# A change to a kernel

A Trainium2 kernel in raw Bass for eight cores. Each change is traced through the code before it is run; then its result is given, and at the end why.

## The inputs

From the reference program:

~~~python
D_MODEL = 1024
BATCH = 1
SEQ = 1024
DEPTH = 1
CHUNK = 64
CONV_DIM = 512
CONV_GROUPS = 8
CONV_WIDTH = 31
N_HEADS = 8
N_KV_HEADS = 2
HEAD_DIM = 64
GQA = N_HEADS // N_KV_HEADS
Q_DIM = N_HEADS * HEAD_DIM
KV_DIM = N_KV_HEADS * HEAD_DIM
MIX_DIM = CONV_DIM + Q_DIM
IN_DIM = 2 * CONV_DIM + Q_DIM + 2 * KV_DIM
WINDOW = 128
WINDOW_CHUNKS = WINDOW // CHUNK
BAND = WINDOW_CHUNKS * CHUNK
D_FF = 2816
N_SUB = 3
RES_WEIGHTS = (0.5, 1.0, 0.5)
EPS = 1e-6
NEG_INF = -1e30
kernel_name = "hymba_conformer_swa_sink_alibi_macaron"
_drawn_inputs = setup_inputs
def setup_inputs(seed: int = 0) -> dict:
    key = jax.random.key(seed)
    ks = jax.random.split(key, 20)
    f32 = jnp.float32
    def nrm(k, shape, fan_in):
        return jax.random.normal(k, shape, f32) * (fan_in ** -0.5)
    return {
        "x": jax.random.normal(ks[0], (BATCH, SEQ, D_MODEL), f32),
        "c": jax.random.normal(ks[1], (BATCH, D_MODEL), f32),
        "ada_w": nrm(ks[2], (DEPTH, D_MODEL, 3 * N_SUB * D_MODEL), D_MODEL),
        "ada_b": 0.01 * jax.random.normal(ks[3], (DEPTH, 3 * N_SUB * D_MODEL), f32),
        "norm_pre": 1.0 + 0.01 * jax.random.normal(ks[4], (DEPTH, N_SUB, D_MODEL), f32),
        "norm_post": 1.0 + 0.01 * jax.random.normal(ks[5], (DEPTH, N_SUB, D_MODEL), f32),
        "ffn1_w_gate": nrm(ks[6], (DEPTH, D_MODEL, D_FF), D_MODEL),
        "ffn1_w_up": nrm(ks[7], (DEPTH, D_MODEL, D_FF), D_MODEL),
        "ffn1_w_down": nrm(ks[8], (DEPTH, D_FF, D_MODEL), D_FF),
        "ffn2_w_gate": nrm(ks[9], (DEPTH, D_MODEL, D_FF), D_MODEL),
        "ffn2_w_up": nrm(ks[10], (DEPTH, D_MODEL, D_FF), D_MODEL),
        "ffn2_w_down": nrm(ks[11], (DEPTH, D_FF, D_MODEL), D_FF),
        "mix_w_in": nrm(ks[12], (DEPTH, D_MODEL, IN_DIM), D_MODEL),
        "conv_w": nrm(ks[13], (DEPTH, CONV_WIDTH, 1, CONV_DIM), CONV_WIDTH),
        "conv_b": 0.01 * jax.random.normal(ks[14], (DEPTH, CONV_DIM), f32),
        "conv_ln_g": 1.0 + 0.01 * jax.random.normal(ks[15], (DEPTH, CONV_DIM), f32),
        "conv_ln_b": 0.01 * jax.random.normal(ks[16], (DEPTH, CONV_DIM), f32),
        "attn_sinks": jax.random.normal(ks[17], (DEPTH, N_HEADS), f32),
        "mix_w_out": nrm(ks[18], (DEPTH, MIX_DIM, D_MODEL), MIX_DIM),
    }
def setup_inputs(seed=0):
    import zlib
    import numpy as np
    out = dict(_drawn_inputs(seed))
    spreads = {}
    factors = {'ada_b': 4.024,
     'norm_pre': 7.872,
     'norm_post': 8.0,
     'conv_b': 64.0,
     'conv_ln_g': 64.0,
     'conv_ln_b': 64.0,
     'attn_sinks': 8.0}
    for name, (base, spread) in spreads.items():
        noise = np.random.default_rng([zlib.crc32(name.encode()), seed]).standard_normal(out[name].shape)
        drawn = base * np.exp(spread * noise) if base else spread * noise
        out[name] = __import__('jax').numpy.asarray(drawn.astype(out[name].dtype))
    for name, factor in factors.items():
        out[name] = (out[name] * factor).astype(out[name].dtype)
    return out
~~~

## The kernel

This version passes the check below. Parts that the changes do not touch are left out, as marked.

~~~python
import numpy as np
import concourse.bass as bass
import concourse.mybir as mybir
from contextlib import ExitStack
from concourse.bass_utils import run_bass_kernel_spmd
F32, F32R = mybir.dt.float32, mybir.dt.float32r
ALU, ACT, AX = mybir.AluOpType, mybir.ActivationFunctionType, mybir.AxisListType
N_CORES = 8
P = 128
SEQ, D = 1024, 1024
KT = D // P
OWN = SEQ // N_CORES
CH = 64
HALO = CH
# ... lines 15 to 17 left out
CONV, TAPS = 512, 31
CT = CONV // P
NH, HD = 8, 64
EPS = 1e-6
RES = (0.5, 1.0, 0.5)
NEG = -1e30
NM = 9
BLK = 2048
RAW = 8
WS = 5
TOK = (HALO + OWN, HALO + OWN, OWN)
ADAB, NPRE, NPOST = 0, NM * KT, NM * KT + 3 * KT
# ... lines 30 to 34 left out
NCOLS = CCOL + KT
TILES = [(t, j) for j in range(CT) for t in "ba"] + [("k", 0), ("v", 0)] + [("q", g) for g in range(4)]
NT = len(TILES)
# ... lines 38 to 44 stand in the diff
def spread(blocks, steps):
    return [[b for n, b in enumerate(blocks) if n * steps // len(blocks) == i] for i in range(steps)]
def unit_steps(f):
    todo = unit_blocks(0, f)
# ... lines 49 to 54 left out
def unit_blocks(w, f):
    if w:
        return [("g2", f + 1, half) for half in range(2) if f + 1 < NU] + [("dn", 1, f)]
    todo = []
    if f + 3 < NF + 2:
        todo += [("gu", f + 3) if f + 3 < NF else ("in", f + 3 - NF)]
    return todo if f else [("gu", 2)] + todo
# ... lines 62 to 64 left out
ADA2 = ada_blocks(6, 7)
ADA0 = ada_blocks(0, 1)
ADA1 = [[]] * ADA1_AT + spread(ada_blocks(2, 3, 4), NF - 3 - ADA1_AT) + [ADA2[:1], ADA2[1:2], []]
GATE1, GATE_2 = ada_blocks(5), ada_blocks(8)
MIX_SPLIT = [("in", n) for n in range(4, NT // 2)] + [("out", 0)]
# ... lines 70 to 88 stand in the diff
def build_program():
    nc = bass.Bass("TRN2", target_bir_lowering=False)
    def ext(name, shape, kind="ExternalInput"):
# ... lines 92 to 98 stand in the diff
    y_d = ext("y", [OWN, D], "ExternalOutput")
    ctx = ExitStack()
    def sb(name, shape, dt=F32):
        return ctx.enter_context(nc.sbuf_tensor(name, shape, dt))
    def sem(name):
        return ctx.enter_context(nc.semaphore(name))
    with ctx:
# ... lines 106 to 110 left out
        work = sb("work", [P, 3 * D])
        xn = work[:, 0:D]
        ybuf, sbuf_s = work[:, D:2 * D], work[:, 2 * D:3 * D]
        tapd = work[:, :].rearrange("p (n k) -> p n k", n=DIAGS)
# ... lines 115 to 121 stand in the diff
        th, sg, a_f = sb("th", [P, 2 * P]), sb("sg", [P, 2 * P]), sb("a_f", [P, 2 * P])
        hf_buf = sb("hf_buf", [P, 2 * 2 * TOK[0]])
        hf = hf_buf[:, :].rearrange("p (n t) -> p n t", n=2)
        tB = sb("tB", [P, 2, TOK[0]])
# ... lines 126 to 134 left out
        ident, ones, fold = sb("ident", [P, P]), sb("ones", [P, P]), sb("fold", [P, HALO])
        cols = sb("cols_sb", [P, NCOLS])
        modacc, modcol = sb("modacc", [P, NM, KT]), sb("modcol", [P, NM, KT])
# ... lines 138 to 146 left out
        pgu = ctx.enter_context(nc.psum_tensor("pgu", [P, 4 * 512], F32))
        py = ctx.enter_context(nc.psum_tensor("py", [P, D], F32))
        ph = ctx.enter_context(nc.psum_tensor("ph", [P, D], F32))
# ... lines 150 to 153 left out
        T = TOK[0]
# ... lines 155 to 161 left out
        tap_col = cols[:, TAPC:TAPC + TAPS * CT].rearrange("p (t c) -> p t c", c=CT)
        convb_col = cols[:, CONVB:CONVB + CT]
        sink_col, valid = cols[:, SINK:SINK + NH], cols[:, VALID:VALID + 1]
# ... lines 165 to 177 stand in the diff
        t_mm, h_hi_r, h_lo_r = sem("t_mm"), sem("h_hi_r"), sem("h_lo_r")
        gate_mm, up_mm, g2_mm, down_mm = sem("gate_mm"), sem("up_mm"), sem("g2_mm"), sem("down_mm")
        halo_mm, py_mm = sem("halo_mm"), sem("py_mm")
        half_r, mean0_r = sem("half_r"), sem("mean0_r")
        gB_r, uB_r, th_r = sem("gB_r"), sem("uB_r"), sem("th_r")
        g_sum, sg_r, u_sum, a_r = sem("g_sum"), sem("sg_r"), sem("u_sum"), sem("a_r")
        th2_r, sg2_r, a2_r, a2_mm, act2_hi_r, act2_lo_r = (
            sem("th2_r"), sem("sg2_r"), sem("a2_r"), sem("a2_mm"), sem("act2_hi_r"), sem("act2_lo_r"))
        gdiag_r, gb_mm, gb_r = sem("gdiag_r"), sem("gb_mm"), sem("gb_r")
        yh_r, fold_mm = sem("yh_r"), sem("fold_mm")
# ... lines 188 to 194 stand in the diff
        pT_mm, pTa_r, pTv_r, o_mm = sem("pT_mm"), sem("pTa_r"), sem("pTv_r"), sem("o_mm")
        o_hi_r, o_lo_r = sem("o_hi_r"), sem("o_lo_r")
        mean_mm, cen_r, sq_r, var_mm = sem("mean_mm"), sem("cen_r"), sem("sq_r"), sem("var_mm")
        lroot_r, yn_r, lth_r, lf_r, c_hi_r, c_lo_r = sem("lroot_r"), sem("yn_r"), sem("lth_r"), sem("lf_r"), sem("c_hi_r"), sem("c_lo_r")
        out_mm, laf_r = sem("out_mm"), sem("laf_r")
        act_self, dve_self, pool_self = sem("act_self"), sem("dve_self"), sem("pool_self")
        class Chain:
            def __init__(self, eng, s):
                self.eng, self.s, self.n = eng, s, 0
            def __call__(self, ins):
                self.n += 1
                ins.then_inc(self.s, 1)
                self.eng.wait_ge(self.s, self.n)
            def mark(self, ins):
                self.n += 1
                ins.then_inc(self.s, 1)
# ... lines 211 to 217 left out
        def raw_at(b):
            n = AT[b]
            return raw[:, n % RAW, :], raw_in[n % RAW], 16 * (n // RAW + 1)
# ... lines 221 to 232 left out
        def split_at(b):
            return WN[b] + 1 + min(WN[b] + 1, len(HALVED))
# ... lines 235 to 241 stand in the diff
        @block.sync
# ... lines 243 to 256 stand in the diff
                            sp.wait_ge(ada_used, 2 * (DVE_ADAS.index(old) + 1))
                    elif old[:2] == ("dn", 0):
                        sp.wait_ge(*used(old))
# ... lines 260 to 267 stand in the diff
                    sp.dma_start(x_own[:, :], x_own_d).then_inc(x_in, 16)
                    sp.dma_start(x_halo[0:HALO, :], x_halo_d).then_inc(xh_in, 16)
            for n in range(2):
                d = slice(n * D // 2, (n + 1) * D // 2)
                sp.wait_ge(x1_r, 3 + n)
                sp.dma_start(y_d[:, d], x_own[:, d]).then_inc(y_out, 16)
            sp.wait_ge(y_out, 32)
        @block.gpsimd
        def _(pool):
            one = Chain(pool, pool_self)
            pool.memset(ones[:, :], 1.0)
# ... lines 279 to 284 stand in the diff
            pool.wait_ge(const_r, 1)
            for n in range(4):
                for hh in range(2):
                    one(pool.memset(slopes[CH * hh:CH * (hh + 1), n:n + 1], -(2.0 ** (-8.0 * (2 * n + hh + 1) / NH))))
# ... lines 289 to 292 left out
            def tap_diags(first, end):
                for n in range(first, end):
# ... lines 295 to 299 left out
                    if n >= DIAGS:
                        pool.wait_ge(tap_mm, n - DIAGS + 1)
                    nc.gpsimd.tensor_scalar(tapd[:, n % DIAGS, :], ident[:, :], tap_of(n), None, ALU.mult).then_inc(tapp_r, 1)
# ... lines 303 to 309 left out
        def _(a):
            one = Chain(a, act_self)
            act_fn = nc.scalar.activation
            def split_hi(b, first=0, end=BLK):
                src, landed, count = raw_at(b)
                a.wait_ge(landed, count)
                if WN[b] >= WS:
                    a.wait_ge(*used(WEIGHTS[WN[b] - WS]))
                act_fn(split_of(b)[0][:, first:end], src[:, first:end], ACT.Copy).then_inc(hi_r, 1)
            def sum_sq(n, src, col, rows, done):
                total = ssq[0:rows, n, col:col + 1]
                one(act_fn(sbuf_s[0:rows, :], src, ACT.Square, accum_out=total))
                act_fn(root[0:rows, n, col:col + 1], total, ACT.Sqrt, bias=eps_col[0:rows, :],
                       scale=1.0 / D).then_inc(done, 1)
            loads = iter(range(8))
# ... lines 325 to 330 stand in the diff
            def pre_norm(s, b=None):
                if s == 0:
                    a.wait_ge(const_r, 1)
                    a.wait_ge(x_in, 16)
                else:
                    a.wait_ge(x1_r, s)
# ... lines 337 to 343 left out
            def first_hats():
                a.wait_ge(rx_r, 1)
                act_fn(ybuf[:, :], x_own[:, :], ACT.Copy, scale=r_x[:, 0:1]).then_inc(xhat_r, 1)
                act_fn(sbuf_s[0:HALO, :], x_halo[0:HALO, :], ACT.Copy, scale=r_x[0:HALO, 1:2]).then_inc(xhath_r, 1)
            def h_hi(s, jj):
                if INPUT_BY[s][jj] == "V":
                    return
                n, T = 4 * s + jj, TOK[s]
                a.wait_ge(t_mm, n + 1)
                a.wait_ge(mods_r, mods_at(3 * s + 1, 2 * jj))
# ... lines 354 to 362 left out
            def ffn1():
                for f in range(NF):
# ... lines 365 to 375 left out
                    act_fn(th[:, 0:T], gs[:, :], ACT.Tanh, scale=0.5).then_inc(th_r, 1)
# ... lines 377 to 381 left out
                    act_fn(uB[:, :], up[:, T:2 * T], ACT.Copy).then_inc(uB_r, 1)
# ... lines 383 to 385 left out
            def act2_hi(f):
# ... lines 387 to 389 left out
                act_fn(act2(f)[:, 0:2 * P], bank(2 + f % 2)[:, 0:2 * P], ACT.Copy).then_inc(act2_hi_r, 1)
            def ffn2():
                for f in range(NU):
                    for n, b in enumerate(unit_blocks(1, f)):
                        if b != EARLY:
# ... lines 395 to 400 stand in the diff
                    act_fn(th[:, :], bank(f % 2)[:, 0:2 * P], ACT.Tanh, scale=0.5).then_inc(th2_r, 1)
                    if f == GATE2:
# ... lines 403 to 405 left out
            def gate(s):
                a.wait_ge(gb_mm, s + 1)
                if s:
                    a.wait_ge(x1_r, s)
                act_fn(gate_b[:, :], (pgu[:, 0:2 * 512], py[:, :], ph[:, :])[s], ACT.Copy).then_inc(gb_r, 1)
            def post_norm(s):
                for n in range(2):
                    d = slice(n * 512, (n + 1) * 512)
                    a.wait_ge(py_mm, 2 * s + n + 1)
                    act_fn(sbuf_s[:, d], py[:, d], ACT.Square, accum_out=half_ssq[:, s, n:n + 1]).then_inc(half_r, 1)
# ... lines 416 to 443 left out
            def tile(ti):
                kind, j = TILES[ti]
                a.wait_ge(proj_mm, ti + 1)
                if ti >= 2:
                    a.wait_ge(tile_r, ti - 1)
# ... lines 449 to 451 left out
                if kind == "b":
                    a.wait_ge(tile_r, ti + 1)
                    if j:
                        a.wait_ge(u_r, j)
                    act_fn(th[:, 0:T], gs[:, :], ACT.Tanh, scale=0.5).then_inc(pth_r, 1)
            def tap_diags(first, end):
                for n in range(first, end):
                    if POOL_DIAG[n]:
                        continue
                    if n >= DIAGS:
                        a.wait_ge(tap_mm, n - DIAGS + 1)
                    if n == 0:
                        a.wait_ge(lnh_r, 1)
                    act_fn(tapd[:, n % DIAGS, :], ident[:, :], ACT.Copy,
                           scale=tap_of(n)).then_inc(tapd_r, 1)
# ... lines 467 to 472 stand in the diff
                done = min(done + 3, DIAGS)
            tile(GLU)
# ... lines 475 to 477 left out
            a.wait_ge(tap_mm, PE_TAPS)
            for n, ct in enumerate(CONV_PE):
# ... lines 480 to 485 stand in the diff
            tile(GLU + 2)
            a.wait_ge(var_mm, 1)
            act_fn(ln_root[:, :], ph[:, 640:768], ACT.Sqrt, bias=eps_col[:, :], scale=1.0 / CONV).then_inc(lroot_r, 1)
# ... lines 489 to 499 left out
            act_fn(v_tok[:, :, :], ph[:, 256:512].rearrange("p (c d) -> p c d", c=2), ACT.Copy).then_inc(vt_r, 1)
            a.wait_ge(lf_r, 1)
            act_fn(mix_c[:, :, 0:OWN], ybuf[:, 512:1024].rearrange("p (c t) -> p c t", c=CT),
                   ACT.Copy).then_inc(c_hi_r, 1)
# ... lines 504 to 526 left out
        def _(dve):
            one = Chain(dve, dve_self)
            TTo, TS, STT = nc.vector.tensor_tensor, nc.vector.tensor_scalar, nc.vector.scalar_tensor_tensor
            def split_lo(b):
                dve.wait_ge(hi_r, split_at(b))
                hi, lo = split_of(b)
                TTo(lo, raw_at(b)[0], hi.bitcast(F32), ALU.subtract).then_inc(lo_r, 1)
            def split_lo_half(b, half):
                at = slice(half * D, (half + 1) * D)
                dve.wait_ge(hi_r, split_at(b) - 1 + half)
                hi, lo = split_of(b)
                TTo(lo[:, at], raw_at(b)[0][:, at], hi[:, at].bitcast(F32), ALU.subtract).then_inc(lo_r, 1)
            def ada(b, r):
                src, landed, count = raw_at(b)
                m, j = b[1] // 4, 2 * (b[1] % 4) + r
                if r == 0:
                    dve.wait_ge(landed, count)
                half = src[:, r * D:(r + 1) * D]
                STT(half, half, 1.0, silu_c[:, :], ALU.mult, ALU.mult,
# ... lines 546 to 566 stand in the diff
                    ins = STT(amul[:, s, at], modcol[:, m, at], 1.0, of(NPRE + KT * s),
                              ALU.add, ALU.mult)
                if part == 2:
                    one(ins)
                    ins = STT(gcol[:, s, at], modcol[:, m, at], RES[s], of(NPOST + KT * s), ALU.mult, ALU.mult)
# ... lines 572 to 589 stand in the diff
                    self.y, self.v, self.t = dst[:, at], var[:, n, at], newt[:, n, at]
                    if halves is None:
                        TS(self.v, ssq[:, n, at], 1.0 / D, EPS, ALU.mult, ALU.add)
# ... lines 593 to 595 left out
                def middle(self):
                    dve.wait_ge(dve_self, self.at)
                    self.at = one.mark(STT(self.t, self.y, self.v, self.y, ALU.mult, ALU.mult))
                def end(self):
                    dve.wait_ge(dve_self, self.at)
                    self.at = one.mark(STT(self.y, self.t, 3.0, self.y, ALU.subtract, ALU.mult))
                def ready(self):
                    dve.wait_ge(dve_self, self.at)
# ... lines 604 to 620 left out
            def h_full(s, jj):
                n, T = 4 * s + jj, TOK[s]
# ... lines 623 to 633 left out
            def h_lo(s, jj):
                n, T = 4 * s + jj, TOK[s]
# ... lines 636 to 647 left out
            def ffn1():
                late = []
                for f in range(NF):
# ... lines 651 to 663 left out
                    STT(sg[:, 0:T], th[:, 0:T], 1.0, gs[:, :], ALU.add, ALU.mult).then_inc(sg_r, 1)
                    dve.wait_ge(uB_r, f + 1)
                    TTo(us[:, :], up[:, 0:T], uB[:, :], ALU.add).then_inc(u_sum, 1)
# ... lines 667 to 670 left out
                    STT(act1(f), us[:, :], 0.5, sg[:, 0:T], ALU.mult, ALU.mult).then_inc(a_r, 1)
                    for b, r in halves[-1:]:
                        ada(b, r)
            def act2_lo(f):
                dve.wait_ge(act2_hi_r, f + 1)
                at = act2(f)
                TTo(at[:, 2 * P:4 * P], bank(2 + f % 2)[:, 0:2 * P], at[:, 0:2 * P].bitcast(F32),
                    ALU.subtract).then_inc(act2_lo_r, 1)
            def ffn2():
                for f in range(NU):
                    for n, b in enumerate(unit_blocks(1, f)):
                        split_lo(b)
# ... lines 683 to 689 stand in the diff
                    dve.wait_ge(th2_r, f + 1)
                    STT(sg[:, :], th[:, :], 1.0, gate_up[:, 0:2 * P], ALU.add, ALU.mult).then_inc(sg2_r, 1)
# ... lines 692 to 694 left out
                    STT(a_f[:, :], sg[:, :], 0.5, gate_up[:, 2 * P:4 * P], ALU.mult, ALU.mult).then_inc(a2_r, 1)
                act2_lo(NU - 1)
            def residual(s):
                dve.wait_ge(gb_r, s + 1)
                for n in range(2):
                    d = slice(n * 512, (n + 1) * 512)
                    dve.wait_ge(half_r, 2 * s + n + 1)
                    if n == 0:
                        TS(mean0[:, s:s + 1], half_ssq[:, s, 0:1], 1.0 / D, EPS, ALU.mult, ALU.add).then_inc(mean0_r, 1)
                    at = one.mark(TTo(xn[:, d], py[:, d], gate_b[:, d], ALU.mult))
# ... lines 705 to 707 left out
                dve.wait_ge(dve_self, at)
                parts = 2 if s == 2 else 1
                for n in range(parts):
                    d = slice(n * D // parts, (n + 1) * D // parts)
                    STT(x_own[:, d], xn[:, d], r_y[:, 0:1], x_own[:, d], ALU.mult, ALU.add).then_inc(x1_r, 1)
            def second_input():
                dve.wait_ge(ssqh_r, 2)
                halo = InverseNorm(r_y, 1, 1)
                dve.wait_ge(x1_r, 1)
                TTo(xn[0:HALO, :], pgu[0:HALO, 2 * 512:4 * 512], gate_b[0:HALO, :], ALU.mult)
                halo.all()
                STT(x_halo[0:HALO, :], xn[0:HALO, :], r_y[0:HALO, 1:2], x_halo[0:HALO, :], ALU.mult,
                    ALU.add).then_inc(x1h_r, 1)
# ... lines 721 to 725 left out
                InverseNorm(r_x, 2, 1).all()
                for n in range(2):
# ... lines 728 to 734 stand in the diff
            def halo_copy():
                dve.wait_ge(halo_mm, 1)
                dve.wait_ge(gb_mm, 1)
                for n in range(2):
                    d = slice(n * 512, (n + 1) * 512)
                    nc.vector.tensor_copy(ybuf[:, d], ph[:, d]).then_inc(yh_r, 1)
            def constants():
# ... lines 742 to 747 left out
                dve.wait_ge(const_r, 1)
                TTo(fold[:, :], ident[:, 0:HALO], ident[:, HALO:P], ALU.add)
                TS(maskadd[:, :], valid, 1.0, NEG, ALU.subtract, ALU.mult)
                one(STT(dist[:, 1, :], dist[:, 1, :], -1.0, dist[:, 1, :], ALU.mult, ALU.max))
# ... lines 752 to 757 stand in the diff
            STT(silu_c[:, :], ybuf[:, :], 1.0, pgu[:, 0:D], ALU.add, ALU.mult).then_inc(silu_r, 1)
            dve.wait_ge(silu_r, 1)
            adas(ADA0[4:5])
# ... lines 761 to 774 left out
            adas(ADA1[NF - 2])
            halo_copy()
            residual(0)
# ... lines 778 to 784 stand in the diff
            def conv_tap(ct, tap):
                src = u_buf[:, ct, HALO - TAPS + 1 + tap:HALO - TAPS + 1 + tap + OWN]
# ... lines 787 to 790 left out
                if tap < 2:
                    if tap == 1 and ct != CONV_DVE[0]:
                        dve.wait_ge(conv_v, CONV_DVE.index(ct))
                    ins = TS(to, src, wt, convb_col[:, ct:ct + 1] if tap == 0 else 0.0, ALU.mult, ALU.add)
                else:
                    dve.wait_ge(dve_self, chain[tap % 2])
                    ins = STT(to, src, wt, to, ALU.mult, ALU.add)
                chain[tap % 2] = one.mark(ins)
                if tap == TAPS - 1:
                    dve.wait_ge(dve_self, one.n)
                    TTo(cacc[:, ct, :], cacc[:, ct, :], codd[:, :], ALU.add).then_inc(conv_v, 1)
            def tile(ti):
                kind, j = TILES[ti]
                b = bank(ti % 4)
                dve.wait_ge(tB_r, ti + 1)
                lo = tB[:, ti % 2, :]
                if kind == "b":
                    TTo(gs[:, :], b[:, 0:T], lo, ALU.add).then_inc(tile_r, 1)
                elif kind == "a":
                    TTo(us[:, :], b[:, 0:T], lo, ALU.add).then_inc(tile_r, 1)
                    dve.wait_ge(tile_r, ti + 1)
# ... lines 812 to 814 left out
                elif kind in "kv":
                    TTo((k_buf if kind == "k" else v_buf)[:, :], b[:, 0:T], lo, ALU.add).then_inc(tile_r, 1)
                else:
                    own = slice(HALO, T)
                    STT(q_buf[:, :, j, :], b[:, own].rearrange("p (c t) -> p c t", c=2), float(HD) ** -0.5,
                        lo[:, own].rearrange("p (c t) -> p c t", c=2), ALU.mult, ALU.add).then_inc(tile_r, 1)
            taps = [(ct, tap) for ct in CONV_DVE for tap in range(TAPS)]
            done = 0
            for ti in range(GLU):
                tile(ti)
                if ti >= 2:
# ... lines 826 to 843 stand in the diff
            last.then_inc(cen_r, 1)
# ... lines 845 to 853 stand in the diff
            one(TTo(ln_var[:, :], ln_var[:, :], ln_r[:, :], ALU.mult))
            one(TTo(ln_var[:, :], ln_var[:, :], ln_r[:, :], ALU.mult))
            one(STT(ln_r[:, :], ln_var[:, :], 3.0, ln_r[:, :], ALU.subtract, ALU.mult))
# ... lines 857 to 863 left out
            nc.vector.tensor_copy(gate_b[:, :], py[:, :]).then_inc(gb_r, 1)
# ... lines 865 to 867 left out
            STT(ybuf[:, 512:1024], ybuf[:, 512:1024], 1.0, ybuf[:, 0:512], ALU.add, ALU.mult).then_inc(lf_r, 1)
# ... lines 869 to 902 left out
            for c in range(2):
                last = TTo(mix_a[:, :, OWN + CH * c:OWN + CH * (c + 1)],
# ... lines 905 to 916 stand in the diff
        def _(pe):
            mm = nc.tensor.matmul
            def transposes(s):
                T = TOK[s]
# ... lines 921 to 936 left out
            def row_part(m, blocks, tiles=range(KT)):
                for i in blocks:
                    src, landed, count = raw_at(("ada", ADA * m + i))
                    pe.wait_ge(landed, count)
                    for k in tiles:
                        last = mm(ph[0:1, i * PAIR:(i + 1) * PAIR], silu_col[:, k:k + 1], src[:, k * PAIR:(k + 1) * PAIR],
# ... lines 943 to 948 stand in the diff
                    last = mm(ph[:, j:j + 1], mod_row[:, j * P:(j + 1) * P], ones[0:1, 0:1], start=True, stop=True)
                last.then_inc(col_mm, 1)
            def project(dst, s, whi, wlo, tiles=range(KT), own=False):
                hv = h_view(s)
                for k in tiles:
                    w = slice(k * P, (k + 1) * P)
                    at, h_k, h_hi = dst[:, 0:2 * T], hv[:, k, :], hv[:, k, 0:T]
                    to = dst[:, 0:T]
                    if own:
                        at, h_k = (x.rearrange("p (c t) -> p c t", c=2)[:, :, HALO:T] for x in (at, h_k))
# ... lines 959 to 1002 left out
            def dn_half(f):
                src, landed, count = raw_at(("dn", 0, f // 2))
# ... lines 1005 to 1025 left out
            def down2(f):
                b = ("dn", 1, f)
                wait_split(pe, b)
                pe.wait_ge(act2_lo_r, f + 1)
                at = act2(f)
# ... lines 1031 to 1047 stand in the diff
                    gate_up(f)
                    if f >= 2:
                        if f % 2:
# ... lines 1051 to 1068 left out
            def ffn2():
                hv = h_view(2)
                for f in range(NU):
                    if f >= 2:
                        pe.wait_ge(a2_r, f - 1)
                    for half in range(2):
# ... lines 1075 to 1079 left out
                        for jj in range(2 * half, 2 * half + 2):
                            tiles = [(k, k - half * KT // 2) for k in (2 * jj, 2 * jj + 1)]
                            if f == 0:
                                pe.wait_ge(*((h_lo_r, 8 + jj + 1) if jj else (h_hi_r, "".join(INPUT_BY)[:9].count("S"))))
# ... lines 1084 to 1087 left out
                                pe.wait_ge(h_lo_r, 8 + 1)
                            for k, i in tiles:
                                last = mm(bank(f % 2), hv[:, k, OWN:2 * OWN], hi[:, i, :], start=False, stop=k == KT - 1)
# ... lines 1091 to 1096 stand in the diff
                down2(NU - 1)
            pe.wait_ge(const_r, 1)
            pe.wait_ge(c_in, 16)
            for n in range(2):
                last = mm(bank(n), ones[0:1, :], c_row[:, n * 512:(n + 1) * 512], start=True, stop=True)
            last.then_inc(c_mm, 1)
            pe.wait_ge(silucol_r, 1)
            row_part(0, range(ADA))
# ... lines 1105 to 1114 stand in the diff
                    wait_split(pe, b)
                if ti >= 4:
                    pe.wait_ge(tile_r, ti - 3)
                hi, lo = (x[:, (ti % 2) * D:(ti % 2 + 1) * D] for x in split_of(b))
                project(bank(ti % 4), 1, hi, lo, own=TILES[ti][0] == "q").then_inc(proj_mm, 1)
            def first_tiles():
                b = ("in", 0)
                wait_split(pe, b)
                for jj in range(4):
                    pe.wait_ge(h_lo_r, 4 + jj + 1)
                    for ti in range(2):
                        hi, lo = (x[:, ti * D:(ti + 1) * D] for x in split_of(b))
                        last = project(bank(ti), 1, hi, lo, range(2 * jj, 2 * jj + 2))
                        if jj == 3:
                            last.then_inc(proj_mm, 1)
# ... lines 1130 to 1136 stand in the diff
                    mm(ph[:, P * i:P * (i + 1)], tapd[:, n % DIAGS, :],
                       u_buf[:, ct, HALO - TAPS + 1 + tap:HALO - TAPS + 1 + tap + OWN],
                       start=tap == 0, stop=tap == TAPS - 1).then_inc(tap_mm, 1)
            def out_rows(kt):
# ... lines 1141 to 1153 left out
                for d in banks:
                    last = mm(py[:, d], mix[:, OWN:2 * OWN], hi[:, d], start=False, stop=False)
                last.then_inc(out_mm, 1)
# ... lines 1157 to 1172 stand in the diff
                last = mm(ph[:, 640:768], ones[:, :], ybuf[:, P * ct:P * (ct + 1)], start=ct == 0, stop=ct == CT - 1)
# ... lines 1174 to 1179 stand in the diff
                last = nc.tensor.transpose(ph[:, 256 + c * P:256 + (c + 1) * P], v_buf[:, c * CH:c * CH + P], ident[:, :])
            last.then_inc(vt_mm, 1)
            pe.wait_ge(tile_r, NT)
# ... lines 1183 to 1190 left out
                last.then_inc(s_mm, 1)
            pe.wait_ge(gb_r, 2)
# ... lines 1193 to 1199 stand in the diff
                    last = nc.tensor.transpose(bank(2 + kv)[:, i * P:(i + 1) * P], s_view[:, 4 * kv + i, :], ident[:, :])
                last.then_inc(pT_mm, 1)
            for kv in range(2):
                pe.wait_ge(pTv_r if kv else pTa_r, 1)
                for c in range(2):
                    at = (4 * kv + 2 * c) * P
# ... lines 1206 to 1215 stand in the diff
_PROGRAM = {}
def kernel(x, c, ada_w, ada_b, norm_pre, norm_post, ffn1_w_gate, ffn1_w_up, ffn1_w_down,
           ffn2_w_gate, ffn2_w_up, ffn2_w_down, mix_w_in, conv_w, conv_b, conv_ln_g, conv_ln_b,
           attn_sinks, mix_w_out):
    def arr(v):
        return np.asarray(v, dtype=np.float32)
    def columns(v):
        return arr(v).reshape(-1, P).T
    shared = {"c_row": np.ascontiguousarray(arr(c).reshape(1, D))}
    def feature_tiles(w):
        w = arr(w)
        return w.reshape(KT, P, -1, P).transpose(2, 1, 0, 3).reshape(-1, P, D)
    def pairs(t):
        return np.ascontiguousarray(t.reshape(-1, 2, P, D).transpose(0, 2, 1, 3)).reshape(-1, P, BLK)
# ... lines 1230 to 1241 stand in the diff
    for i, d in enumerate((ffn1_w_down, ffn2_w_down)):
        shared[f"dn{i}"] = pairs(arr(d)[0])
# ... lines 1244 to 1247 left out
    for kind, j in TILES:
        at = starts[kind](j)
# ... lines 1250 to 1252 left out
    for kt in range(KT):
        at = [kt * P] if kt < CT else [CONV + (kt - 4) * HD, CONV + kt * HD]
# ... lines 1255 to 1273 left out
~~~

## The check

Each version is built for the chip and then run in the instruction-level simulator with its race detector on. The run must end, and the outputs must be finite and agree with the reference within bounds. A version can fail by a data race, a semaphore race, a deadlock, NaN or inf, wrong values, a read of memory that it has not written, or a refusal by the build. The simulator fills memory that was never written with NaN and refuses most reads of bytes that still belong to an earlier tile.

## Change 1, to the kernel above

~~~diff
--- before.py
+++ after.py
@@ -38,7 +38,7 @@
 GLU = 2 * CT
 DIAGS = 24
 ADA = KT // 2
-ROW_BLOCKS = {0: ADA, 5: 3, 8: 3}
+ROW_MODS = {0: (0, 1, 2, 3), 5: (0, 1, 2, 3), 6: (2, 3), 7: (0, 1, 2, 3), 8: (0, 1, 2, 3)}
 PAIR = 2 * P
 def ada_blocks(*mods):
     return [("ada", ADA * m + n) for m in mods for n in range(ADA)]
@@ -70,19 +70,19 @@
 CONV_DVE, CONV_PE = (0, 1), (2, 3)
 PE_TAPS = TAPS * len(CONV_PE)
 POOL_DIAG = [n % 5 in (1, 3) if n < DIAGS else n % 4 == 1 for n in range(PE_TAPS)]
-MIX = [("in", 2), *GATE1[:2], ("in", 3), *GATE1[2:], ("row", 1), ("in", 4), ADA2[2], ("in", 5), ADA2[3],
-       ("in", 6), ("out", 0), ("out", 1), ADA2[4], ("out", 2), ADA2[5], ("out", 3), ("g2", 0, 0), ADA2[6], ADA2[7],
-       *GATE_2[:ROW_BLOCKS[8]], ("g2", 0, 1), ("row", 2)]
+GROUPS = [GATE1, ADA2[2:6], ADA2[6:8], GATE_2]
+MIX = [("in", 2), *GROUPS[0], *GROUPS[1][:2], ("in", 3), *GROUPS[1][2:], ("in", 4), ("in", 5), ("in", 6), ("out", 0), *GROUPS[2],
+       ("out", 1), ("out", 2), ("out", 3), ("g2", 0, 0), ("g2", 0, 1), *GROUPS[3]]
 STREAM = [ADA0[n] for n in (0, 1, 4, 2, 3, 5, 6)] + [("gu", 0), ADA0[7], ("gu", 1)]
 for unit in range(NF):
     STREAM += unit_down(unit) + unit_blocks(0, unit) + ADA1[unit]
 STREAM += MIX
 for unit in range(NU):
-    STREAM += unit_blocks(1, unit) + (GATE_2[ROW_BLOCKS[8]:] if unit == 0 else [])
+    STREAM += unit_blocks(1, unit)
 AT = {b: n for n, b in enumerate(STREAM)}
-WEIGHTS = [b for b in STREAM if b[0] not in ("ada", "row") and b[:2] != ("dn", 0)]
+WEIGHTS = [b for b in STREAM if b[0] != "ada" and b[:2] != ("dn", 0)]
 WN = {b: n for n, b in enumerate(WEIGHTS)}
-PE_ADAS = [b for b in STREAM if b[0] == "ada" and b[1] % ADA < ROW_BLOCKS.get(b[1] // ADA, 0)]
+PE_ADAS = [b for b in STREAM if b[0] == "ada" and b[1] % ADA in ROW_MODS.get(b[1] // ADA, ())]
 DVE_ADAS = [b for b in STREAM if b[0] == "ada" and b not in PE_ADAS]
 HALVED = (("gu", 0), ("gu", 1))
 EARLY = ("g2", 1, 0)
@@ -92,7 +92,7 @@
         return nc.dram_tensor(name, shape, F32, kind=kind).ap()
     x_own_d, x_halo_d = ext("x_own", [OWN, D]), ext("x_halo", [HALO, D])
     c_d, cols_d = ext("c_row", [1, D]), ext("cols", [P, NCOLS])
-    ada_d, rows_d = ext("ada", [4 * NM, P, BLK]), ext("gate_rows", [2, 1, BLK])
+    ada_d = ext("ada", [4 * NM, P, BLK])
     gu_d, g2_d = ext("gu", [NF, P, BLK]), ext("g2", [NU, 2, P, BLK])
     dn_d = [ext(f"dn{i}", [NF // 2, P, BLK]) for i in range(2)]
     in_d, out_d = ext("w_in", [NT // 2, P, BLK]), ext("w_out", [KT // 2, P, BLK])
@@ -115,7 +115,9 @@
         gate_b = sb("gate_b", [P, D])
         pT = xn
         silu_c = sb("silu_c", [P, D])
-        silu_col, tanh_col = sb("silu_col", [P, KT]), sb("tanh_col", [P, KT])
+        silu_pad, tanh_col = sb("silu_pad", [P, KT, 32]), sb("tanh_col", [P, KT])
+        silu_col = silu_pad[:, :, 0]
+        mod_rows = silu_c[:, :]
         c_row = x_halo[0:1, :]
         gB, uB = sb("gB", [P, TOK[0]]), sb("uB", [P, TOK[0]])
         gs, us = sb("gs", [P, TOK[0]]), sb("us", [P, TOK[0]])
@@ -165,13 +167,15 @@
         s_view = sbuf_s[:, :].rearrange("p (i k) -> p i k", i=NH)
         gate_buf = (ybuf, gate_b, x_halo)
         mod_row = xn[0:1, :]
+        mod_bank = (ph, py, py, ph)
+        mod_cols = (ph[:, 768:768 + KT], py[:, 512:512 + KT], py[:, 512:512 + KT], ph[:, 768:768 + KT])
         raw_in = [sem(f"raw_in{i}") for i in range(RAW)]
         c_in, cols_in, x_in, xh_in = sem("c_in"), sem("cols_in"), sem("x_in"), sem("xh_in")
         y_out = sem("y_out")
         const_r, dist_r, iota_r, lnh_r = sem("const_r"), sem("dist_r"), sem("iota_r"), sem("lnh_r")
         c_mm, thc_r, silu_r = sem("c_mm"), sem("thc_r"), sem("silu_r")
         thcol_r, silucol_r = sem("thcol_r"), sem("silucol_r")
-        row_mm, row_r, col_mm = sem("row_mm"), sem("row_r"), sem("col_mm")
+        row_mm, row_r, col_mm, grp_r = sem("row_mm"), sem("row_r"), sem("col_mm"), sem("grp_r")
         ada_used, mods_r = sem("ada_used"), sem("mods_r")
         hi_r, lo_r = sem("hi_r"), sem("lo_r")
         ssq_r, ssqh_r, rx_r, xhat_r, xhath_r = sem("ssq_r"), sem("ssqh_r"), sem("rx_r"), sem("xhat_r"), sem("xhath_r")
@@ -188,7 +192,7 @@
         x1_r, x1h_r = sem("x1_r"), sem("x1h_r")
         proj_mm, tB_r, tile_r = sem("proj_mm"), sem("tB_r"), sem("tile_r")
         pth_r, u_r = sem("pth_r"), sem("u_r")
-        tapd_r, tapp_r, tap_mm, grow_r = sem("tapd_r"), sem("tapp_r"), sem("tap_mm"), sem("grow_r")
+        tapd_r, tapp_r, tap_mm = sem("tapd_r"), sem("tapp_r"), sem("tap_mm")
         conv_v, conv_a = sem("conv_v"), sem("conv_a")
         vt_mm, vt_r = sem("vt_mm"), sem("vt_r")
         s_mm, s_r, mx_r, p_r, pn_r = sem("s_mm"), sem("s_r"), sem("mx_r"), sem("p_r"), sem("pn_r")
@@ -235,7 +239,7 @@
         def split_of(b):
             return w_hi[:, WN[b] % WS, :], w_lo[:, WN[b] % WS, :]
         def mods_at(m, j=KT - 1):
-            return m + 1 + (m > 1 or m == 1 and j >= KT // 2)
+            return {0: 1, 1: 2 + (j >= KT // 2), 2: 4, 3: 5, 4: 6, 5: 8, 6: 9, 7: 11, 8: 12}[m]
         def wait_split(eng, b):
             eng.wait_ge(lo_r, split_at(b))
         block = ctx.enter_context(nc.Block())
@@ -243,14 +247,12 @@
         def _(sp):
             sp.dma_start(c_row[:, :], c_d).then_inc(c_in, 16)
             sp.dma_start(cols[:, :], cols_d).then_inc(cols_in, 16)
-            sources = {"ada": lambda b: ada_d[b[1]], "row": lambda b: rows_d[b[1] - 1], "gu": lambda b: gu_d[b[1]], "g2": lambda b: g2_d[b[1], b[2]],
+            sources = {"ada": lambda b: ada_d[b[1]], "gu": lambda b: gu_d[b[1]], "g2": lambda b: g2_d[b[1], b[2]],
                        "dn": lambda b: dn_d[b[1]][b[2]], "in": lambda b: in_d[b[1]], "out": lambda b: out_d[b[1]]}
             for n, b in enumerate(STREAM):
                 if n >= RAW:
                     old = STREAM[n - RAW]
-                    if old[0] == "row":
-                        sp.wait_ge(grow_r, old[1])
-                    elif old[0] == "ada":
+                    if old[0] == "ada":
                         if old in PE_ADAS:
                             sp.wait_ge(row_mm, PE_ADAS.index(old) + 1)
                         else:
@@ -260,8 +262,6 @@
                     else:
                         wait_split(sp, old)
                 dst, landed, _ = raw_at(b)
-                if b[0] == "row":
-                    dst = dst[0:1, :]
                 sp.dma_start(dst, sources[b[0]](b)).then_inc(landed, 16)
                 if n == 3:
                     sp.wait_ge(c_mm, 1)
@@ -279,6 +279,7 @@
             pool.memset(ssq[:, :, :], 1.0)
             pool.memset(root[:, :, :], 1.0)
             pool.memset(eps_col[:, :], EPS)
+            pool.memset(silu_pad[:, :, :], 0.0)
             one(pool.memset(ident[:, :], 0.0))
             pool.affine_select(out=ident[:, :], in_=ident[:, :], compare_op=ALU.not_equal, fill=1.0,
                                base=0, pattern=[[-1, P]], channel_multiplier=1).then_inc(const_r, 1)
@@ -325,6 +326,14 @@
             def modulation_row():
                 a.wait_ge(row_mm, ADA)
                 act_fn(mod_row, ph[0:1, :], ACT.Copy).then_inc(row_r, 1)
+            def group_rows(g):
+                a.wait_ge(row_mm, PE_ADAS.index(GROUPS[g][-1]) + 1)
+                if g:
+                    a.wait_ge(col_mm, g + 1)
+                else:
+                    a.wait_ge(ada_used, 2 * len(DVE_ADAS))
+                width = PAIR * len(GROUPS[g])
+                act_fn(mod_rows[:, 0:width], mod_bank[g][:, 0:width], ACT.Copy).then_inc(grp_r, 1)
             def load_table(fn):
                 n = next(loads)
                 act_fn(loaded[:, n:n + 1], eps_col[:, :], fn)
@@ -395,6 +404,8 @@
                             split_hi(b)
                         if f and n == 0:
                             act2_hi(f - 1)
+                    if f == 0:
+                        group_rows(3)
                     a.wait_ge(g2_mm, 2 * f + 2)
                     if f:
                         a.wait_ge(sg2_r, f)
@@ -467,6 +478,8 @@
             done = 0
             for ti in range(GLU):
                 tile(ti)
+                if ti in (2, 6):
+                    group_rows(ti // 4)
                 if ti % 2:
                     split_hi(MIX_SPLIT[ti // 2])
                 tap_diags(done, min(done + 3, DIAGS))
@@ -480,6 +493,7 @@
                 last = act_fn(cacc[:, ct, :], ph[:, P * n:P * (n + 1)], ACT.Identity, bias=convb_col[:, ct:ct + 1])
             last.then_inc(conv_a, 1)
             split_hi(("out", 1))
+            group_rows(2)
             split_hi(("out", 2))
             a.wait_ge(cen_r, 1)
             act_fn(ybuf[:, 0:512], cacc[:, :, :].rearrange("p c t -> p (c t)"), ACT.Square).then_inc(sq_r, 1)
@@ -546,21 +560,27 @@
                     accum_out=modacc[:, m, j:j + 1]).then_inc(ada_used, 1)
                 if m == 1 and j % 4 == 3:
                     modulation(m, j - 3, j + 1)
-                elif m not in (1, 7) and j == KT - 1:
-                    modulation(m, 2 * ROW_BLOCKS.get(m, 0), KT)
+                elif m > 1 and j == 2 * (ADA - len(ROW_MODS.get(m, ()))) - 1:
+                    modulation(m, 0, j + 1)
             def adas(blocks):
                 for b in blocks:
                     for r in range(2):
                         ada(b, r)
-            def modulation(m, first, end):
+            def modulation(m, first, end, group=None):
                 s, part, at = m // 3, m % 3, slice(first, end)
-                if m == 0:
+                sums = modacc[:, m, at]
+                if group is not None:
+                    dve.wait_ge(col_mm, group + 2)
+                    c = 2 * GROUPS[group].index(("ada", ADA * m + first // 2))
+                    sums = mod_cols[group][:, c:c + end - first]
+                elif m == 0:
                     dve.wait_ge(col_mm, 1)
+                    sums = ph[:, at]
                 else:
                     dve.wait_ge(ada_used, 2 * (DVE_ADAS.index(("ada", ADA * m + (end - 1) // 2)) + 1))
                 def of(n):
                     return cols[:, n + first:n + end]
-                ins = STT(modcol[:, m, at], ph[:, at] if m == 0 else modacc[:, m, at], 0.5, of(ADAB + KT * m),
+                ins = STT(modcol[:, m, at], sums, 0.5, of(ADAB + KT * m),
                           ALU.mult, ALU.add)
                 if part == 1:
                     one(ins)
@@ -572,18 +592,9 @@
                 ins.then_inc(mods_r, 1)
             def gate_diag(s):
                 dve.wait_ge(mods_r, mods_at(3 * s + 2))
-                for j in range(2 * ROW_BLOCKS[3 * s + 2] if s else 0, KT):
+                for j in range(KT):
                     last = TS(gate_buf[s][:, j * P:(j + 1) * P], ident[:, :], gcol[:, s, j:j + 1], None, ALU.mult)
                 last.then_inc(gdiag_r, 1)
-            def gate_row(s):
-                src, landed, count = raw_at(("row", s))
-                m = 3 * s + 2
-                width = PAIR * ROW_BLOCKS[m]
-                row = gate_buf[s][0:1, 0:width]
-                dve.wait_ge(landed, count)
-                dve.wait_ge(row_mm, PE_ADAS.index(("ada", ADA * m + ROW_BLOCKS[m] - 1)) + 1)
-                one(STT(row, ph[0:1, 0:width], 0.5, src[0:1, 0:width], ALU.mult, ALU.add))
-                STT(row, row, -0.5 * RES[s], src[0:1, D:D + width], ALU.mult, ALU.mult).then_inc(grow_r, 1)
             class InverseNorm:
                 def __init__(self, dst, n, col, halves=None):
                     at = slice(col, col + 1)
@@ -683,7 +694,7 @@
                         if f and n == 0:
                             act2_lo(f - 1)
                     if f == 1:
-                        adas(GATE_2[ROW_BLOCKS[8]:])
+                        modulation(8, 0, KT, 3)
                     if f == GATE2 - 1:
                         gate_diag(2)
                     gate_up = bank(f % 2)
@@ -728,7 +739,6 @@
                     d = slice(n * D // 2, (n + 1) * D // 2)
                     TS(sbuf_s[0:HALO, d], x_halo[0:HALO, d], r_x[0:HALO, 1:2], None, ALU.mult).then_inc(xhath_r, 1)
             def third_input():
-                modulation(7, 0, KT)
                 dve.wait_ge(ssq_r, 5)
                 InverseNorm(r_x, 4, 0).all()
                 own_hat()
@@ -752,6 +762,7 @@
                 TS(dist[:, 0, 0:HALO], dist[:, 1, 0:HALO], valid, maskadd[:, 0:1], ALU.mult, ALU.add)
                 nc.vector.tensor_copy(dist[:, 0, HALO:P], dist[:, 1, HALO:P]).then_inc(dist_r, 1)
             dve.wait_ge(thcol_r, 1)
+            dve.wait_ge(const_r, 1)
             STT(silu_col[:, :], tanh_col[:, :], 1.0, cols[:, CCOL:CCOL + KT], ALU.add, ALU.mult).then_inc(silucol_r, 1)
             constants()
             dve.wait_ge(thc_r, 1)
@@ -778,7 +789,6 @@
             second_input()
             h_input(1)
             split_lo(("in", 2))
-            adas(GATE1[ROW_BLOCKS[5]:])
             dve.wait_ge(lnh_r, 1)
             dve.wait_ge(dist_r, 1)
             chain = [0, 0]
@@ -826,18 +836,17 @@
                     for ct, tap in taps[done:done + 5]:
                         conv_tap(ct, tap)
                     done += 5
-                if ti in (0, 1, 4, 5):
-                    ada(ADA2[2 + ti // 4], ti % 2)
-                if ti == 1:
-                    gate_row(1)
+                if ti == 4:
+                    modulation(5, 0, KT, 0)
                 if ti % 2:
                     split_lo(("in", 3 + ti // 2))
+            modulation(6, KT // 2, KT, 1)
+            modulation(7, 0, KT // 2, 1)
             tile(GLU)
             tile(GLU + 1)
             for ct, tap in taps[done:]:
                 conv_tap(ct, tap)
             split_lo(("out", 0))
-            ada(ADA2[4], 0)
             dve.wait_ge(mean_mm, 1)
             for ct in range(CT):
                 last = STT(cacc[:, ct, :], ph[:, 512:640], -1.0 / CONV, cacc[:, ct, :], ALU.mult, ALU.add)
@@ -845,9 +854,8 @@
             gate_diag(1)
             split_lo(("out", 1))
             tile(GLU + 2)
-            ada(ADA2[4], 1)
             split_lo(("out", 2))
-            adas(ADA2[5:6])
+            modulation(7, KT // 2, KT, 2)
             dve.wait_ge(lroot_r, 1)
             TS(ln_var[:, :], ph[:, 640:768], 1.0 / CONV, EPS, ALU.mult, ALU.add)
             one(nc.vector.reciprocal(ln_r[:, :], ln_root[:, :]))
@@ -905,12 +913,10 @@
                            bank(0)[:, 256 * c:256 * (c + 1)].rearrange("p (g t) -> p g t", g=4),
                            mix_a[:, :, CH * c:CH * (c + 1)].bitcast(F32), ALU.subtract)
             last.then_inc(o_lo_r, 1)
-            adas(ADA2[6:8])
             split_lo(("g2", 0, 1))
             residual(1)
             third_input()
             h_input(2)
-            gate_row(2)
             ffn2()
             residual(2)
         @block.tensor
@@ -943,6 +949,20 @@
                                   start=k == 0, stop=k == KT - 1)
                     if k == KT - 1:
                         last.then_inc(row_mm, 1)
+            def group_mm(g, blocks):
+                for i in blocks:
+                    src, landed, count = raw_at(GROUPS[g][i])
+                    pe.wait_ge(landed, count)
+                    dst = mod_bank[g][:, i * PAIR:(i + 1) * PAIR]
+                    for k in range(KT):
+                        q = slice(32 * (k % 4), 32 * (k % 4) + 32)
+                        last = mm(dst[q, :], silu_pad[:, k, :], src[:, k * PAIR:(k + 1) * PAIR], start=k < 4, stop=k >= 4)
+                    last.then_inc(row_mm, 1)
+            def group_down(g):
+                pe.wait_ge(grp_r, g + 1)
+                for j in range(2 * len(GROUPS[g])):
+                    last = mm(mod_cols[g][:, j:j + 1], mod_rows[:, j * P:(j + 1) * P], ones[:, 0:1], start=True, stop=True)
+                last.then_inc(col_mm, 1)
             def row_down():
                 pe.wait_ge(row_r, 1)
                 for j in range(KT):
@@ -1031,17 +1051,10 @@
                 rows_out([(at[:, r * P:(r + 1) * P], at[:, (2 + r) * P:(3 + r) * P], *halves(b)[r]) for r in range(2)],
                          f == 0, f == NU - 1, down_mm)
             def gate(s):
-                if s:
-                    pe.wait_ge(grow_r, s)
                 pe.wait_ge(gdiag_r, s + 1)
-                row = PAIR * ROW_BLOCKS[3 * s + 2] if s else 0
                 for first in range(0, D, PAIR):
                     d = slice(first, first + PAIR)
-                    dst = (pgu, py, ph)[s][:, d]
-                    if first < row:
-                        last = mm(dst, ones[0:1, :], gate_buf[s][0:1, d], start=True, stop=True)
-                    else:
-                        last = mm(dst, ones[:, :], gate_buf[s][:, d], start=True, stop=True)
+                    last = mm((pgu, py, ph)[s][:, d], ones[:, :], gate_buf[s][:, d], start=True, stop=True)
                 last.then_inc(gb_mm, 1)
             def ffn1():
                 for f in range(NF):
@@ -1091,6 +1104,8 @@
                         last.then_inc(g2_mm, 1)
                     if f:
                         down2(f - 1)
+                    else:
+                        group_down(3)
                     if f == GATE2:
                         gate(2)
                 act_rows(NU - 1)
@@ -1105,10 +1120,10 @@
             row_down()
             transposes(0)
             ffn1()
-            row_part(5, range(0, 2))
-            row_part(5, [2], range(KT // 2))
+            group_mm(0, range(4))
+            pe.wait_ge(x1_r, 1)
+            group_mm(1, range(0, 2))
             transposes(1)
-            row_part(5, [2], range(KT // 2, KT))
             def tile(ti):
                 b = ("in", ti // 2)
                 if ti % 2 == 0:
@@ -1130,7 +1145,6 @@
             def conv(i):
                 ct = CONV_PE[i]
                 pe.wait_ge(u_r, ct + 1)
-                pe.wait_ge(grow_r, 1)
                 for tap in range(TAPS):
                     n = TAPS * i + tap
                     pe.wait_ge(*diag_by(n))
@@ -1157,16 +1171,25 @@
             first_tiles()
             for ti in range(2, GLU):
                 tile(ti)
+                if ti == 2:
+                    group_mm(1, range(2, 4))
+                if ti == 3:
+                    group_down(0)
+                if ti == 7:
+                    group_down(1)
             tile(GLU)
             tile(GLU + 1)
             for i in range(len(CONV_PE)):
                 conv(i)
+            pe.wait_ge(mods_r, mods_at(6) + 1)
+            group_mm(2, range(2))
             pe.wait_ge(conv_v, len(CONV_DVE))
             pe.wait_ge(conv_a, 1)
             for ct in range(CT):
                 last = mm(ph[:, 512:640], ones[:, :], cacc[:, ct, :], start=ct == 0, stop=ct == CT - 1)
             last.then_inc(mean_mm, 1)
             tile(GLU + 2)
+            group_down(2)
             tile(GLU + 3)
             pe.wait_ge(sq_r, 1)
             for ct in range(CT):
@@ -1174,6 +1197,7 @@
             last.then_inc(var_mm, 1)
             tile(GLU + 4)
             tile(GLU + 5)
+            pe.wait_ge(mods_r, mods_at(7))
             gate(1)
             pe.wait_ge(tile_r, GLU + 2)
             for c in range(2):
@@ -1193,7 +1217,6 @@
             for kt in range(CT):
                 out_rows(kt)
             pe.wait_ge(vt_r, 1)
-            row_part(8, [0], range(KT // 2))
             for kv in range(2):
                 pe.wait_ge(pn_r, kv + 1)
                 for i in range(4):
@@ -1206,10 +1229,9 @@
                     last = mm(bank(0)[kv * HD:(kv + 1) * HD, 256 * c:256 * (c + 1)],
                               v_tok[:, c, kv * HD:(kv + 1) * HD], pT[:, at:at + 2 * P], start=True, stop=True)
             last.then_inc(o_mm, 1)
-            row_part(8, [0], range(KT // 2, KT))
             for kt in range(CT, KT):
                 out_rows(kt)
-            row_part(8, range(1, ROW_BLOCKS[8]))
+            group_mm(3, range(4))
             transposes(2)
             ffn2()
     return nc
@@ -1230,12 +1252,10 @@
     ada = arr(ada_w)[0].reshape(D, NM, D).transpose(1, 0, 2)
     blocks = []
     for m, w in enumerate(ada):
-        by_pe = ROW_BLOCKS.get(m, 0)
         natural = w.reshape(KT, P, ADA, PAIR).transpose(2, 1, 0, 3).reshape(ADA, P, BLK)
-        blocks += [natural[:by_pe], pairs(w.T.reshape(KT, P, D))[by_pe:]]
-    shared["ada"] = np.concatenate(blocks)
-    shared["gate_rows"] = np.stack([np.concatenate([arr(ada_b)[0].reshape(NM, D)[3 * s + 2], arr(norm_post)[0, s]])
-                                    for s in (1, 2)]).reshape(2, 1, BLK)
+        turned = pairs(w.T.reshape(KT, P, D))
+        blocks += [(natural if n in ROW_MODS.get(m, ()) else turned)[n] for n in range(ADA)]
+    shared["ada"] = np.stack(blocks)
     shared["gu"] = np.concatenate([feature_tiles(arr(w)[0]) for w in (ffn1_w_gate, ffn1_w_up)], axis=2)
     both = np.stack([arr(w)[0].reshape(2, KT // 2, P, NU, 2 * P) for w in (ffn2_w_gate, ffn2_w_up)], axis=4)
     shared["g2"] = np.ascontiguousarray(both.transpose(3, 0, 2, 1, 4, 5)).reshape(NU, 2, P, BLK)
~~~

### Trace

1. Hunks in order.
- Constants: `ROW_BLOCKS` becomes `ROW_MODS`. The "row" blocks leave `STREAM`; `GROUPS`, `MIX` and the gate-2 blocks are reordered.
- Buffers: `gate_rows` is gone, `silu_pad` [P,8,32] is new, and `mod_rows` aliases `silu_c`. `mod_bank`/`mod_cols` lie in `ph` and `py`. `grp_r` replaces `grow_r`.
- `mods_at` becomes a table. SP loses its row case.
- Pool clears `silu_pad`.
- ACT gains `group_rows`, at ti 2, at ti 6, after `out` 1 and in ffn2 f=0.
- DVE: `modulation` can read PSUM, `gate_row` and late `adas` go, and `gate_diag` writes all eight blocks.
- PE gains `group_mm`/`group_down`, and `gate` becomes uniform. The host packing follows `ROW_MODS`.

2. New operand. `silu_col = silu_pad[:, :, 0]` is [P,8] with step 32. Are the other 31 columns zero before PE reads them? Pool's memset precedes `one(pool.memset(ident...))` and the `affine_select` that raises `const_r`. DVE now does `dve.wait_ge(const_r, 1)` before writing column 0, and PE waited `silucol_r`. Zeros and column 0 are both ordered before PE. Growth is 992 bytes per partition; the SBUF total cannot be formed from the printed lines.

3. `group_mm` arithmetic. For k=0..3, `q` is 0:32, 32:64, 64:96, 96:128 with `start=k < 4`; k=4..7 add to the same quadrants. lhsT is [128,32], rhs [128,256], output [32,256] fp32, inside one bank. Does k=1's start clear k=0's bits? The Trainium skill, PSUM page, gives a bank × quadrant zero region and calls groups in different quadrants independent. Block i+1 in the same bank does clear block i's bits, but block i is finished and its data stays. Output starts 0/32/64/96 are legal column tiles on the TensorE page.

4. `group_down`. All 128 partitions are written: one real row per quadrant plus 31 zero rows. `mm(mod_cols[g][:, j:j+1], mod_rows[:, j*P:...], ones[:, 0:1])` sums over partitions, so it adds the four partial sums. Each column is the full dot product over k, and `modulation` still applies 0.5 and the bias.

5. Counts on `row_mm`. `row_part(0)` gives 4; G0 makes 8, G1 10 then 12, G2 14, G3 18. `PE_ADAS` in stream order is mod 0 (4), G0, G1, G2, G3, so `index(GROUPS[g][-1]) + 1` is 8, 12, 14, 18. These agree.

6. Counts on `mods_r`. m1's first half:1; m0:2; m1's second half:3; m2:4; m3:5; m4:6. m6 has two DVE blocks, so `2*(4-2)-1 = 3` fires `modulation(6,0,4)`: 7. Then m5: 8, m6 second half: 9, m7 halves: 10 and 11, m8: 12. The table has 5→8, 6→9, 7→11, 8→12. For m5 the trigger is j == -1, never, so it is not emitted twice. `mods_at(6) + 1` = 10 is exactly m7's first half.

7. Column offsets. G1 is blocks 26..29: `modulation(6,4,8,1)` finds 26 at index 0, columns 512:516; `modulation(7,0,4,1)` finds 28 at index 2, columns 516:520. G2 is 30, 31: `("ada",28+2)` is index 0. G0 and G3 start at 0. All match.

8. `silu_c` reused as `mod_rows`: does a DVE `ada` still read it? DVE adas are m1..m4 (16 blocks) plus 24 and 25, 18 in all; `group_rows(0)` waits `ada_used` 36. The last, `adas(ADA1[NF - 2])`, precedes `halo_copy`. Later groups wait `col_mm` g+1, which is `group_down(g-1)` done reading. Closed.

9. `ph` for G0. The old `row_part(5)` wrote columns 0:768 of `ph` at the same PE point, so the earlier halo use was already ordered for its two banks; the fold lines are left out. ACT copies at ti 2; PE `group_down(0)` waits `grp_r` 1 and then writes column 768 on. `conv` follows on PE, using bank 0 (columns 0:256) while DVE reads bank 1 in `modulation(5,...)`: different banks. Mean matmuls reach bank 1 only after `conv_v` 2, later on DVE than that modulation.

10. `py` for G1. `pe.wait_ge(x1_r, 1)` follows residual(0)'s reads, which follow ACT's squares through `half_r`. Do `transposes(1)` use `py` in between? Those lines are left out. Tile projections use `bank(ti % 4)`. ACT copies after `row_mm` 12; `group_down(1)` waits `grp_r` 2; `group_mm(2)` waits `mods_r` 10, after both DVE reads. `group_down(2)` waits `grp_r` 3; `gate(1)` waits `mods_r` 11 before overwriting `py`. Closed apart from the unseen transposes.

11. `ph` for G3. PE has waited `vt_r` (256:512), `conv_a` (0:256) and, by `gate(1)`, the modulation reads; the old mod-8 rows also entered both banks here. ACT reads at f=0, PE writes 768 on after `grp_r` 4, and DVE reads at f=1 after `col_mm` 5. `gate(2)` needs `gdiag_r` 3, and `gate_diag(2)` waits `mods_r` 12. Ordered.

12. Raw ring, MIX positions: in2 0, G0 1-4, G1 5,6, in3 7, G1 8,9, in4..in6 10-12, out0 13, G2 14,15, out1..out3 16-18, g2 19,20, G3 21-24. Position p needs p-8 released. in4 at ACT ti=1 needs position 2, released by `group_mm(0)` before `transposes(1)`. out0 at ti=7 needs position 5, also earlier. G2's second needs in3's split at DVE ti=1. out1 and out2 need positions 8 and 9, used after PE tile 2. G3 needs out0, G2, out1. None waits forward.

13. Cross waits. DVE at ti=4 waits `col_mm` 2: PE after tile 3, ACT after tile 2, whose `tile_r` 3 DVE has given. After its loop DVE waits `col_mm` 3: PE after tile 7, ACT after tile 6. ACT `group_rows(2)` needs `group_mm(2)`, which needs conv and `mods_r` 10, both free of the out1 copy. DVE `modulation(7,4,8,2)` waits `col_mm` 4 after tile 10, whose `cen_r` is already raised. ffn2: ACT reaches `group_rows(3)` after splitting f=0's blocks; with five split slots, `dn` 0 needs only out3 used. No cycle.

14. Gate buffers. `gate_diag(1)` now fills all of `gate_b`, whose last readers are earlier DVE instructions. `gate_diag(2)` fills `x_halo`, whose second-layer ACT reader is waited on before `InverseNorm(r_x, 2, 1)` by `ssq_r`/`ssqh_r` lines partly left out. `ADAB` and `NPOST` columns cover every mod, replacing `gate_rows`. Host: `blocks` is 36 arrays [P,BLK], stacked to [36,P,BLK], with natural layout exactly where PE reads.

15. Weighing. No printed line gives a fault. The riskiest new access is G1's stay in `py` across `transposes(1)` and the handover to G2, the latter closed by `pe.wait_ge(mods_r, mods_at(6) + 1)`. Remaining doubt lies in the unseen transpose destination and SBUF total. The forecast is a pass.

Verdict before the run: it passes the check (chance of passing: 80 in 100).

### Result

The version passed the check.

## Why change 1 passed

A near version failed with a data race:

~~~text
RaceCondition: Single-core race (core 0)
WRITE(silu_pad) without proper synchronization with prior op WRITE(silu_pad) which is Pool instruction #9, but this WRITE is only synchronized with Pool instructions through #4.
Prior Instruction I-280 :  PL Memset out=[dt.float32@silu_pad_set:[[256, 128], [1, 256]]] mode=Const constant=0 
[cut]
~~~

From that version to this one:

~~~diff
--- before.py
+++ after.py
@@ -763,4 +763,5 @@
                 nc.vector.tensor_copy(dist[:, 0, HALO:P], dist[:, 1, HALO:P]).then_inc(dist_r, 1)
             dve.wait_ge(thcol_r, 1)
+            dve.wait_ge(const_r, 1)
             STT(silu_col[:, :], tanh_col[:, :], 1.0, cols[:, CCOL:CCOL + KT], ALU.add, ALU.mult).then_inc(silucol_r, 1)
             constants()
~~~

The place that the near version shows breaking is column 0 of `silu_pad`. Earlier `silu_col` was a tensor of its own, which the printed lines never show Pool clearing, so DVE's `STT(silu_col[:, :], ...)` needed only `thcol_r`. Now `silu_col = silu_pad[:, :, 0]` lies inside the bytes of `pool.memset(silu_pad[:, :, :], 0.0)`, a write by another engine.

`dve.wait_ge(const_r, 1)` before the STT keeps it right. `const_r` is raised by the `affine_select`, issued after that memset. The Trainium skill's GPSIMD page has each core finish its share of one instruction before the next, and completion needs all eight cores, so the count implies that the memset has landed.

The near version lacks this line. Its message calls the memset Pool instruction #9 and the later write synchronized only through #4. The `const_r` wait inside `constants()` comes after the STT, too late. A late memset could put zeros over column 0; that effect is not run.

The deciding rule is the message's: a write over another engine's write must be ordered after it. PE's own `pe.wait_ge(const_r, 1)` and its wait on `silucol_r` cover the matmul reads, but cannot order the two writes.

On a chip. No chip run of this version is shown, and a pass in the simulator leaves that open.

The trace in hindsight. The forecast was right. Step 2 decided it: it names the memset, the `affine_select` that raises `const_r`, and the added DVE wait. Step 15 ranked `py` as riskier, though the near version broke at `silu_pad`. The recount of `row_mm` (8, 12, 14, 18), `mods_r` from 4 up to 12, `ada_used` 36 and the stream positions agrees with the code. Steps 9, 10 and 14 rested partly on left-out lines, and step 11 partly on where the old rows stood. The result settles the SBUF total for the build and, for the simulator, the doubt over `transposes(1)` and `py`.

To carry over. When a small tensor becomes a strided view of a larger padded buffer that another engine clears, check that the engine writing the view waits for the clear, not only that the final reader does.
